# Conditioned transformer block with two SwiGLU feed-forwards and a recurrent mixer

A Trainium2 kernel in Tile, and a series of changes to it. Each change is traced through the code, then its result is given.

The kernel runs a feed-forward, a mixer and a last feed-forward over 256 tokens of width 2048, and forms its modulation and gate columns in `adac` one tile at a time through `ada_tile`. Weights are loaded as fp32, split by ScalarE and VectorE into high and low `F32R` parts, and multiplied by TensorE into PSUM banks. In `last_ffn` most of the work is a list of steps, each with an optional `prep`; `flow` issues preps until `AHEAD` = 3 split weights wait, then the step's matmuls, and runs the functions registered with `beside` after the prep of their index. `fast_group` builds one weight group from seven products per quad plus, with one quad, plain ones, following a plan string such as `S4`. Pools with tags such as `slot` (6 buffers), `row` (2), `raw` (4) and `x` (1) hold the tiles; Tile derives the waits from tile accesses, and `Pinned` keeps the instructions issued through it in code order.

## The inputs

The reference program's inputs, by name, type and shape:

~~~text
x: float32 [1, 256, 2048]
c: float32 [1, 2048]
w_ada: float32 [1, 2048, 18432]
b_ada: float32 [1, 18432]
ffn1_w13: float32 [1, 2048, 11264]
ffn1_w2: float32 [1, 5632, 2048]
w_in: float32 [1, 2048, 6152]
b_in: float32 [1, 6152]
mlstm_norm_g: float32 [1, 4, 256]
rg_conv_w: float32 [1, 4, 1024]
rg_conv_b: float32 [1, 1024]
rg_wa: float32 [1, 8, 128, 128]
rg_ba: float32 [1, 1024]
rg_wx: float32 [1, 8, 128, 128]
rg_bx: float32 [1, 1024]
rg_lambda: float32 [1, 1024]
w_out: float32 [1, 2048, 2048]
ffn2_w13: float32 [1, 2048, 11264]
ffn2_w2: float32 [1, 5632, 2048]
ln_g: float32 [1, 3, 2048]
ln_b: float32 [1, 3, 2048]
~~~

## The kernel

This version passes the check below. Parts that the changes do not touch are left out, as marked.

~~~python
from contextlib import ExitStack, contextmanager
from itertools import chain
import numpy as np
import concourse.bass as bass
import concourse.tile as tile
from concourse import mybir
from concourse._compat import with_exitstack
from concourse.masks import make_identity
F32 = mybir.dt.float32
F32R = mybir.dt.float32r
AF = mybir.ActivationFunctionType
ALU = mybir.AluOpType
P = 128
D = 2048
S = 256
KT = D // P
NT = S // P
DFF = 5632
NFF = DFF // P
H = 4
DH = 256
CW = 4
RG_C = 8.0
ALPHA = float(2.0 ** 0.25)
EPS = 1e-5
GRP = 8
STAGES = (3, 4, 4, 5)
RAMP = 24
KEPT = 3
EARLY = ((0, 0), (0, 1), (1, 0), (1, 1))
RAMP_RATE = (1.0, 0.8, 1.0, 0.6)
FFN1_RATE = 0.88
MIX_RATE = 0.5
SLOT = 2176
DOUBLE = ()
BY_DMA = ()
AHEAD = 3
S4 = "P1 t X t P5 X P6 P3 X P7 P2 G P4 G X V V"
S2 = "P1 t G t P5 X P6 P3 G P7 P2 X P4 V V"
D6 = "P1 t X t P5 X P6 P3 X P7 P1 P2 X P5 P4 X P6 P3 P2 X P7 P4"
class Held:
    def __init__(self, tile):
        self.tile = tile
    def __getitem__(self, key):
        if isinstance(self.tile, list):
            p, t, c = key
            return self.tile[t][p, c]
        return self.tile[key]
@with_exitstack
def block_kernel(ctx: ExitStack, tc: tile.TileContext, a: dict, out: bass.AP):
    nc = tc.nc
    cst = ctx.enter_context(tc.tile_pool(name="cst", bufs=1))
    big = ctx.enter_context(tc.tile_pool(name="big", bufs=1))
    wp = ctx.enter_context(tc.tile_pool(name="wp", bufs=1))
    psp = ctx.enter_context(tc.tile_pool(name="psp", bufs=8, space=bass.MemoryType.PSUM))
    sm = ctx.enter_context(tc.tile_pool(name="sm", bufs=4))
    ph = ctx.enter_context(tc.tile_pool(name="ph", bufs=1))
    def slot(name, dtype=F32):
        return ph.tile([P, SLOT], dtype, tag="slot", bufs=6, name=name)
    def spare():
        return [slot(w, F32R)[:, 0:2048] for w in ("sh", "sl")]
    def bank(name):
        return psp.tile([P, 512], F32, tag="ps", name=name)
# ... lines 64 to 66 left out
    def raw_tile(name):
        n_raw[0] += wide[0]
        if wide[0] and n_raw[0] % 3 == 0:
            return slot(name)[:, 0:D]
        return wp.tile([P, 2048], F32, tag="raw", bufs=4, name=name)
    credit = [0.0, 0.0]
    fine = [False]
    def load(src, name, into=None, raw=None):
        tick()
        if raw is None:
            raw = raw_tile("r" + name)
        queue().dma_start(raw, src)
        return raw, name, into
    def split(tile, act, low):
        raw, name, into = tile
        hi, lo = into() if into else [wp.tile([P, 2048], F32R, tag=w, bufs=3, name=w[0] + name) for w in ("hi", "lo")]
# ... lines 83 to 89 left out
    def load_w(src, name, into=None):
        return split(load(src, name, into), nc.scalar, nc.vector)
    def cut(t, w):
        return t[:, w] if len(t.shape) == 2 else t[:, w.start // P:w.stop // P, :]
    def like(ap, t):
        return ap if len(t.shape) == 2 else ap.rearrange("p (a b) -> p a b", b=P)
    class Pinned:
        def __init__(self, engine):
            self.engine = engine
            self.last = None
        def __getattr__(self, op):
            def issue(*args, **kw):
                self.last = getattr(self.engine, op)(*args, **kw)
                tc.keep_in_program_order(self.last)
                return self.last
            return issue
    V, A, G, T, Q = (Pinned(e) for e in (nc.vector, nc.scalar, nc.gpsimd, nc.tensor, nc.sync))
    def queue():
        return Q if wide[0] or fixed[0] else nc.sync
    @contextmanager
    def behind():
        with ExitStack() as stack:
            for e in (V, A, G):
                stack.enter_context(tc.issue_after(e.last.ins))
            yield
    ident = cst.tile([P, P], F32, name="ident")
    make_identity(nc, ident)
    mhalf = cst.tile([P, 1], F32, name="mhalf")
    nc.gpsimd.memset(mhalf, -0.5)
    def rows_of(ps, col):
        for k in range(4):
            T.matmul(ps[:, k * P:(k + 1) * P], col[:, k:k + 1].to_broadcast([P, P]), ident, start=True, stop=True)
    def idle(ps, n):
        for _ in range(n):
            T.matmul(ps[:, 0:P], ident, ident, start=True, stop=True)
    def row_tile(name):
        return big.tile([P, D], F32, tag="row", bufs=2, name=name)
    scb = row_tile("scb")
    sc = cst.tile([P, KT], F32, name="sc")
# ... lines 129 to 134 left out
    def tokens(name):
        return big.tile([P, NT, D], F32, tag="x", name=name)
    x = Held(tokens("x0"))
    u2 = big.tile([P, KT, 2, S], F32R, name="u2")
    uh, ul = u2[:, :, 0, :], u2[:, :, 1, :]
    badac = cst.tile([P, 3, 3, KT], F32, name="badac")
    adac = cst.tile([P, 3, 3, KT], F32, name="adac")
    modc = adac[:, :, 0:2, :]
    gate = Held(row_tile("gate0"))
    dr = ctx.enter_context(tc.tile_pool(name="dr", bufs=1, space=bass.MemoryType.DRAM))
    rowd = dr.tile([KT, P], F32, name="rowd")
    xd = dr.tile([P, NT, D], F32, name="xd")
    todo = list(enumerate(_ada_tiles()))
    def ada_tile(vec=nc.vector, parts=1, raw=None):
        i, (s, j, kt) = todo.pop(0)
        raw = raw_tile(f"ada{i}") if raw is None else raw
        base = badac[:, s, j, kt:kt + 1]
        cs = [slice(n * D // parts, (n + 1) * D // parts) for n in range(parts)]
        for c in cs:
            queue().dma_start(raw[:, c], a["w_ada"][i][:, c])
        for n, c in enumerate(cs):
            to = adac[:, s, j, kt:kt + 1] if n == parts - 1 else sc[:, n:n + 1]
            vec.tensor_tensor_reduce(raw[:, c], raw[:, c], scb[:, c], 1.0, base, ALU.mult, ALU.add, to)
            base = to
    def ada_until(s, j, kt):
        while any(key == (s, j, kt) for _, key in todo):
            ada_tile(V if wide[0] else nc.vector)
    def tick():
        credit[0] += credit[1]
        while todo and credit[0] >= 1.0:
            credit[0] -= 1.0
            ada_tile(V if wide[0] else nc.vector)
    def gate_rows(s, weight):
        ps = bank(f"adag{s}")
        nc.tensor.transpose(ps[0:KT, 0:P], adac[:, s, 2, :], ident)
        row = sm.tile([KT, P], F32, tag="grow", bufs=1, name=f"grow{s}")
        nc.scalar.mul(row, ps[0:KT, 0:P], weight)
        nc.gpsimd.dma_start(rowd, row)
        if s == 2:
            gate.tile = row_tile("gate2")
        nc.gpsimd.dma_start(gate[:, :], rowd.rearrange("a b -> (a b)").rearrange("(o n) -> o n", o=1).to_broadcast([P, D]))
    def rstd_of(var, name):
        v = sm.tile([P, 1], F32, tag="ve", name="ve" + name)
        nc.gpsimd.tensor_scalar_add(v, var, EPS)
        r = sm.tile([P, 1], F32, tag="rs", name="rs" + name)
        nc.gpsimd.tensor_tensor(r, v, mhalf, op=ALU.pow)
        return r
    def modulate(s, ns, k0, k, act=nc.scalar, vec=nc.vector, kept=None):
        for kt in range(k0, k0 + k, 2):
# ... lines 184 to 189 left out
            u = sm.tile([P, 2, S], F32, tag="u", bufs=2, name=f"u{s}_{kt}")
# ... lines 191 to 206 left out
    def both(k):
        return u2[:, k].rearrange("p w b -> p (w b)")
    def stat_u(ps, hl):
        hi, lo = hl
        for k in range(KT):
            nc.tensor.matmul(ps, hi[:, k * P:(k + 1) * P], both(k), start=k == 0, stop=False)
        for k in range(KT):
            nc.tensor.matmul(ps[:, 0:S], lo[:, k * P:(k + 1) * P], uh[:, k, :], start=False, stop=k == KT - 1)
    def mov_t(ps, hl, acth, actl, k0, t, first, last, pe=nc.tensor, **kw):
        hi, lo = hl
        tk = slice(t * P, (t + 1) * P)
# ... lines 218 to 223 left out
        return end
    def mov_u(ps, hl, k, t, first, last, between=lambda: None, both=True):
        hi, lo = hl
        tk = slice(t * P, (t + 1) * P)
# ... lines 228 to 235 left out
    def mov_low(ps, hl, k, t, last=False):
        o = like(ps, hl[0])
        for j in range(4):
            w = slice(j * 512, (j + 1) * 512)
            T.matmul(o, ul[:, 4 * k + j, t * P:(t + 1) * P], cut(hl[0], w), start=False, stop=last and j == 3)
    def mov_w(pss, hl, acth, actl, k0, first, last, pe=nc.tensor):
        for t in range(NT):
            end = mov_t(pss[t], hl, acth, actl, k0, t, first, last, pe)
        return end
    def half(t):
        return lambda: [u[:, :, t * P:(t + 1) * P] for u in (uh, ul)]
    def rows(k):
        return lambda: [u2[:, i:i + 4].rearrange("p a w b -> p (a w b)") for i in (k, k + 4)]
    def residual(s, t, n, y, sts, add=None):
        c = slice(n * 512, (n + 1) * 512)
        g = sm.tile([P, 512], F32, tag="gy", bufs=2, name=f"gy{s}{t}{n}")
# ... lines 252 to 255 left out
    def scale_x():
        for t in range(NT):
            A.mul(x[:, t, :], x[:, t, :], ALPHA)
    def rstd_in_order(var, nm, sign=1.0):
        v = sm.tile([P, 1], F32, tag="ve", name="ve" + nm)
        G.tensor_scalar(v, var, sign, EPS, op0=ALU.mult, op1=ALU.add)
        r = sm.tile([P, 1], F32, tag="rs", name="rs" + nm)
        G.tensor_tensor(r, v, mhalf, op=ALU.pow)
        return r
    def boundary(s, ps, hls, order, mm, sts, following, gated=False):
# ... lines 266 to 271 left out
        if following:
            late = [k for k in range(4) if k not in ready]
            fw.update((k, load(tiles[k], f"{nm}{k}")) for k in late)
            sbt = sm.tile([P, 2], F32, tag="sb", bufs=1, name=f"sb{s}")
# ... lines 276 to 282 left out
        def take(t, n):
            gy = ps[t, n]
            if not gated:
                gy = sm.tile([P, 512], F32, tag="gy", bufs=2, name=f"gy{s}{t}{n}")
# ... lines 287 to 292 left out
        def norm(t, early={}):
            mv = sm.tile([P, 2], F32, tag="mv", name=f"mvp{s}{t}")
            V.bn_aggr(mv, sts[t].rearrange("p a b -> p (a b)"))
            r = rstd_in_order(mv[:, 1:2], f"p{s}{t}")
            sq = sums[t] = sm.tile([P, 2, 4], F32, tag="sq", bufs=2, name=f"sq{s}{t}")
            if early:
                nm_ = sm.tile([P, 2], F32, tag="nb", name=f"nbn{s}{t}")
                A.mul(nm_[:, 0:1], mv[:, 0:1], -1.0)
                diag = sm.tile([P, 512], F32, tag="gy", bufs=2, name=f"dm{s}{t}")[:, 0:P]
# ... lines 302 to 309 left out
            for n in sorted(range(4), key=lambda n: n in early):
                c = cs[n]
                if following:
                    V.scalar_tensor_tensor(x[:, t, c], x[:, t, c], r, b[:, c], op0=ALU.mult, op1=ALU.add,
                                           accum_out=sq[:, 0, n:n + 1])
                    junk = sm.tile([P, 512], F32, tag="gy" if t else "u", bufs=2, name=f"junk{s}{t}{n}")
# ... lines 316 to 321 left out
            if following:
                tot = tots[t] = sm.tile([P, 4], F32, tag="tot", bufs=2, name=f"tot{s}{t}")
# ... lines 324 to 328 left out
                nm_ = sm.tile([P, 2], F32, tag="nb", name=f"nbn{s}{t}")
# ... lines 330 to 339 left out
        def turned(t, n, k):
            pt = bank(f"tu{s}{t}_{k}")
            for j in range(4):
                T.transpose(pt[:, j * P:(j + 1) * P], n[:, (4 * k + j) * P:(4 * k + j + 1) * P], ident)
            return pt
        def u_of(t, pt, k, u=None, js=range(4)):
            if u is None:
                u = sm.tile([P, 4, P], F32, tag="u", bufs=2, name=f"u{s}{t}_{k}")
# ... lines 348 to 357 left out
        def u_low(t, u, k):
            tk = slice(t * P, (t + 1) * P)
            V.tensor_sub(ul[:, 4 * k:4 * k + 4, tk], u, uh[:, 4 * k:4 * k + 4, tk].bitcast(F32))
        def whole_t(ps, raw, u, j, first, last):
            T.matmul(ps, u[:, j, :], raw[:, cs[j]], start=first, stop=last)
        def place(name):
            return [wp.tile([P, 2048], F32R, tag=w, bufs=3, name=w[0] + name) for w in ("hi", "lo")]
        def high(raw, hl, i0=0, i1=4):
            for c in cs[i0:i1]:
                A.copy(cut(hl[0], c), like(raw[:, c], hl[0]))
        def low(raw, hl):
            for c in cs:
                V.tensor_sub(cut(hl[1], c), like(raw[:, c], hl[1]), cut(hl[0], c).bitcast(F32))
        def warm(ps, col):
            T.matmul(ps, col.to_broadcast([P, P]), gate[:, 0:512], start=True, stop=True)
        def takes(t, ns):
            for n in ns:
                yield from take(t, n)
        def run(steps, m=100):
            for _ in range(m):
                if next(steps, steps) is steps:
                    return
# ... lines 380 to 402 left out
        left = [3 * len(order[1]) + 9]
        def go(m):
            run(other, m)
            left[0] -= m
# ... lines 407 to 423 left out
        def turn(t, n, k):
            pt[k] = turned(t, n, k)
# ... lines 426 to 433 left out
        us[0] = sm.tile([P, 4, P], F32, tag="u", bufs=2, name=f"u{s}0_0")
# ... lines 435 to 518 left out
    def new_stats(s):
        return [sm.tile([P, 4, 6], F32, tag="sts", bufs=2, name=f"sts{s}{t}") for t in range(NT)]
    def ffn(s, w13, w2, start, following):
# ... lines 522 to 529 left out
        def new_h(gi):
            hts[gi] = [slot(f"{w}{gi}", F32R)[:, 0:GRP * S].rearrange("p (a b) -> p a b", a=GRP) for w in ("hth", "htl")]
# ... lines 532 to 545 left out
        def swiglu(b, t, g, v):
            sg = sm.tile([P, 512], F32, tag="u", bufs=2, name=f"sg{s}{b}{t}")
            nc.scalar.activation(sg, g, AF.Silu)
            nc.vector.tensor_mul(sg, sg, v)
            to_turn.append((b, t, sg))
# ... lines 551 to 572 left out
        def ramp(ns):
# ... lines 574 to 577 left out
            for st, k in enumerate(STAGES):
# ... lines 579 to 585 left out
                def tile_of(i):
                    if i not in hls:
                        hls[i] = split(load(a["w13_r"][n_w + i], f"ra{n_w + i}"),
                                       A if first else nc.scalar, V if wide[0] else nc.vector)
                    return hls[i]
# ... lines 591 to 609 left out
                if first:
# ... lines 611 to 615 left out
                    def load_raw(j):
                        for c in (slice(0, 512), slice(512, 2048)):
                            nc.sync.dma_start(raws[j][:, c], a["w13_r"][j][:, c])
                    load_raw(0)
                    us = sm.tile([P, 2, S], F32, tag="u", bufs=2, name="u0_0"), sm.tile([P, 2, S], F32, tag="u", bufs=2, name="u0_2")
                    def first_u(kt):
                        u = us[kt // 2][:, kt % 2, :]
                        A.activation(u, u if kt else turned[0], AF.Identity,
                                     bias=modc[:, 0, 0, kt:kt + 1], scale=modc[:, 0, 1, kt:kt + 1])
                    def cast_u(kt):
                        u = us[kt // 2][:, kt % 2, :]
                        A.copy(uh[:, kt, :], u)
                        V.tensor_sub(ul[:, kt, :], u, uh[:, kt, :].bitcast(F32))
# ... lines 629 to 654 left out
                for b in range(RAMP // 4):
                    for p in range(2):
                        if b == RAMP // 4 - 1 and p == (k > 2) and not last:
                            k1 = k0 + k
                            tile_of(3 * k - 1)
                            wide[0] = st < len(STAGES) - 2
                            ahead = load(a["w13_r"][n_w + 3 * k], f"ra{n_w + 3 * k}")
                            unsplit = [] if first else None
                            if not first:
                                ahead = split(ahead, nc.scalar, V if wide[0] else nc.vector)
                            ada_until(0, 1, k1 + STAGES[st + 1] - 1)
# ... lines 666 to 669 left out
                        else:
                            pss = banks(b, p)
                            with ExitStack() as stack:
                                for m in made if b < 2 else ():
                                    stack.enter_context(tc.issue_after(m.ins))
                                if st == 1 and (b, p) == (0, 0):
                                    for j in range(k):
                                        for t in range(NT):
# ... lines 678 to 680 left out
                                else:
                                    end = products(b, p, pss, 0, k)
                                for i in range(k if first else 0, 0 if last else min(3 * k, ((2 * b + p + 3) * k + 3) // 4)):
                                    tile_of(i)
                        if b != KEPT:
                            for t in range(NT):
                                if first:
                                    A.copy(part[b, p][t], pss[t])
                                else:
                                    (nc.vector if last else V).tensor_add(part[b, p][t], part[b, p][t], pss[t])
                        if first and b < 2 and p:
                            tile_of(4 + b)
                        turn_one(end)
                    if last and b < 4:
                        g, v = (kept if b == KEPT else {p: part[b, p] for p in range(2)}).values()
                        for t in range(NT):
# ... lines 697 to 699 left out
        def g1(gi):
            grp = groups[gi]
            if gi == 2:
# ... lines 703 to 707 left out
                for t in range(NT):
                    swiglu(*to_make.pop(0))
                return
            if gi == 3:
# ... lines 712 to 716 left out
        def g2(gi):
            grp = groups[gi]
            hth, htl = hts[gi]
            nk = len(grp) // 4
            for n in range(4):
                c = slice(n * 512, (n + 1) * 512)
# ... lines 723 to 729 left out
                for t in range(NT):
                    if gi == 0:
                        evac.append(nc.scalar.copy(yacc[t][:, c], pss[t]))
                    else:
                        nc.vector.tensor_add(yacc[t][:, c], yacc[t][:, c], pss[t])
# ... lines 735 to 749 left out
        g2(0)
        for gi in range(2, len(groups)):
            g1(gi)
            if gi == len(groups) - 2:
                ada_until(s, 2, KT - 1)
                gate_rows(s, 0.5)
                credit[0] -= 2.0
            if gi == len(groups) - 1:
                credit[:] = 0.0, 0.0
                g2_kept(gi - 1)
            else:
                g2(gi - 1)
                if gi == len(groups) - 2:
                    for t in range(NT):
                        for n in range(4):
                            residual(s, t, n, yacc[t][:, n * 512:(n + 1) * 512], None)
        ada_until(s + 1, 1, KT - 1)
        hth, htl = hts[len(groups) - 1]
        credit[:] = 0.0, 0.0
        fine[0] = True
        hls = [load_w(w2[(NFF // 4 - 1) * 4 + n], f"w2{s}l{n}", (spare, half(0), half(1), None)[n]) for n in range(4)]
        boundary(s, ps_last, hls, ((0, 1, 2, 3), (3, 0, 1, 2)),
                 lambda ps, t, n: mov_t(ps, hls[n], hth, htl, 0, t, False, True), sts, following)
    def last_ffn(s, w13, w2):
        n_b = NFF // 4
        yacc = []
        sts = new_stats(s)
        hts, to_turn = {}, []
        steps, extras, n_prep = [], {}, [0]
        fixed[0] = True
        credit[:] = 0.0, 0.0
        def step(pe, prep=None, after=None):
            steps.append((pe, prep, after))
            n_prep[0] += prep is not None
        def beside(fs, at=0, every=1):
            for k, f in enumerate(fs):
                extras.setdefault(n_prep[0] + at + k * every, []).append(f)
        def flow():
            hls, late, n, m = {}, [], 0, 0
            for i, (pe, prep, after) in enumerate(steps):
                for f in late:
                    f()
                while n < len(steps) and (n <= i or len(hls) < AHEAD):
                    if steps[n][1]:
                        hls[n] = steps[n][1]()
                        for f in extras.get(m, ()):
                            f()
                        m += 1
                    n += 1
                pe(hls.pop(i, None))
                late = after() or [] if after else []
            for f in late:
                f()
        def fresh(src, name, raw=None):
            return load(src, name, None, raw)
        def halves(tile, w="", into=None):
            return split((tile[0], tile[1] + w, into), A, V)
        def turn():
            def pe(_):
                b, t, sg = to_turn.pop(0)
                if b not in hts:
                    h = slot(f"ht{b}", F32R)[:, 0:2048].rearrange("p (w a b) -> p w a b", w=2, a=4)
                    hts[b] = h[:, 0], h[:, 1]
                now.append((b, t, bank(f"th{b}{t}")))
                for j in range(4):
                    T.transpose(now[0][2][:, j * P:(j + 1) * P], sg[:, j * P:(j + 1) * P], ident)
            def after():
                b, t, ps = now.pop()
                hth, htl = hts[b]
                tk = slice(t * P, (t + 1) * P)
                ps = ps.rearrange("p (a b) -> p a b", a=4)
                A.copy(hth[:, :, tk], ps)
                V.tensor_sub(htl[:, :, tk], ps, hth[:, :, tk].bitcast(F32))
            now = []
            step(pe, None, after)
        def x_step(kg, n, pss, k, last, after=None):
            def pe(hl):
                if n not in pss:
                    pss[n] = [bank(f"py{kg}_{n}_{t}") for t in range(NT)]
                mov_w(pss[n], hl, *hts[kg], 0, not k, last, T)
            step(pe, lambda: halves(fresh(w2[kg * 4 + n], f"w2{s}_{kg}_{n}")), after)
        def x_steps(kgs, ns):
            pss = {}
            def evac(n):
                if not yacc:
                    yacc.extend(slot(f"yacc{t}")[:, 0:D] for t in range(NT))
                c = slice(n * 512, (n + 1) * 512)
                for t in range(NT):
                    if kgs[0] == 0:
                        A.copy(yacc[t][:, c], pss[n][t])
                    else:
                        V.tensor_add(yacc[t][:, c], yacc[t][:, c], pss[n][t])
            for n in ns:
                yield lambda n=n: x_step(kgs[0], n, pss, 0, False)
                yield lambda n=n: x_step(kgs[1], n, pss, 1, True, lambda: evac(n))
        def first_group(passed):
            pg, ps, hl0, _ = passed
            pv, sg = [ps], []
            def pe(hl, k):
                if not k:
                    pv.append(bank(f"fv{s}b1"))
                mov_w(pv, hl or hl0, uh, ul, k * 4, k == 0, k == 3, T)
            def silu():
                for t in range(NT):
                    sg.append(sm.tile([P, 512], F32, tag="u", bufs=2, name=f"sg{s}0{t}"))
                    A.activation(sg[t], pg[t], AF.Silu)
            def done():
                for t in range(NT):
                    V.tensor_mul(sg[t], sg[t], pv[t])
                    to_turn.append((0, t, sg[t]))
            for k in range(4):
                step(lambda hl, k=k: pe(hl, k), (lambda k=k: halves(fresh(w13[4 + k], f"fv{s}b{k}"))) if k else None,
                     {0: silu, 3: done}.get(k))
        def plain_group(b):
            pss, sg = {}, []
            def pe(hl, p, k):
                if not k:
                    pss[p] = [bank(f"f{'gv'[p]}{s}{b}{t}") for t in range(NT)]
                mov_w(pss[p], hl, uh, ul, k * 4, k == 0, k == 3, T)
            def silu():
                for t in range(NT):
                    sg.append(sm.tile([P, 512], F32, tag="u", bufs=2, name=f"sg{s}{b}{t}"))
                    A.activation(sg[t], pss[0][t], AF.Silu)
            def done():
                for t in range(NT):
                    V.tensor_mul(sg[t], sg[t], pss[1][t])
                    to_turn.append((b, t, sg[t]))
            for p in range(2):
                for k in range(4):
                    step(lambda hl, p=p, k=k: pe(hl, p, k),
                         lambda p=p, k=k: halves(fresh(w13[8 * b + 4 * p + k], f"f{'gv'[p]}{s}_{b}{k}")),
                         (silu, done)[p] if k == 3 else None)
                    if not p and k in (1, 2):
                        turn()
        def sums(q, to):
            f = []
            def add(t):
                if not t:
                    f.append(raw_tile(f"sums{q}").rearrange("p (a b) -> p a b", b=P))
                tk, k = slice(t * P, (t + 1) * P), slice(8 * q, 8 * q + 8)
                V.tensor_add(f[0][:, 8 * t:8 * t + 8, :], uh[:, k, tk].bitcast(F32), ul[:, k, tk].bitcast(F32))
            def mix(half):
                a11, a12, a21, a22 = (f[0][:, 4 * i:4 * i + 4, :] for i in range(4))
                if not half:
                    V.tensor_sub(a22, a21, a22)
                    V.tensor_sub(a21, a21, a11)
                else:
                    V.tensor_sub(a11, a22, a11)
                    V.tensor_add(a12, a12, a11)
                    ws[q] = to()
                    A.copy(ws[q][0], f[0])
            def low():
                V.tensor_sub(ws[q][1], f[0], ws[q][0].bitcast(F32))
            def both():
                add(0)
                add(1)
            return [both, lambda: mix(0), lambda: mix(1), low]
        def in_x():
            both = big.tile([P, 2, KT, P], F32R, tag="x", name="ws0")
            return both[:, 0], both[:, 1]
        def in_slot():
            return [t.rearrange("p (a b) -> p a b", b=P) for t in (
                slot("ws1", F32R)[:, 0:2048], big.tile([P, D], F32R, tag="row", bufs=2, name="ws1l"))]
        def fast_group(b, quads, xs, plan, row_c):
            i = 8 * b
            single = quads == 1
            dma = b in BY_DMA
            W, f, ps, seen_, done, made = {}, {}, {}, {}, {}, set()
            uses = {"2": quads + 2 * single, "4": quads + 2 * single, "5": quads, "3": quads}
            u = uh, ul
            def part(key, hl, h, k0, t, first, last, again=False):
                if first and key not in ps or (key == "1" and first):
                    ps[key] = bank(f"f{key}{b}")
                mov_t(ps[key], hl, *h, k0, t, first, last, T, skip_group_check=again)
            def normal(key, hl, h, k0, t):
                seen_[key] = n = seen_.get(key, 0) + 1
                part(key, hl, h, k0, t, n == 1, n == uses[key])
            def raw(q, k, row=False):
                n = f"fw{s}_{b}{2 * q + k}"
                return fresh(w13[i + 2 * q + k], n, row_tile(n) if row else None)
            def keep(key, tag, q, bk="1"):
                if q == 0:
                    f[key] = sm.tile([P, 512], F32, tag=tag, bufs=2, name=f"f{key}{s}{b}")
# ... lines 933 to 935 left out
            def end(w, q):
                later = []
                done[w] = done.get(w, 0) + 1
                if w == "P1":
                    keep("1", "u", q)
                elif w == "P6":
                    keep("2", "gy", q)
                elif w == "P7":
                    keep("3", "u", q)
                    if q:
                        V.tensor_add(f["5"], f["5"], f["3"])
                elif w == "P5" and q == quads - 1:
                    keep("5", "gy", 0, "5")
                elif w == "P3" and q:
                    V.tensor_add(f["2"], f["2"], f["5"])
                    V.tensor_add(f["2"], f["2"], ps["3"])
                elif w == "V" and q:
                    V.tensor_add(f["2"], f["2"], ps["5"])
                    V.tensor_add(f["5"], f["5"], ps["1"])
                for t, (key, g, v, first, last) in enumerate((("2", "1", "2", "P1", "P3"), ("4", "3", "5", "P7", "P7"))):
                    if ("g", t) not in made and seen_.get(key) == uses[key] and done.get(first) == quads:
                        made.add(("g", t))
                        V.tensor_add(f[g], f[g], ps[key])
                        A.activation(f[g], f[g], AF.Silu)
                    if ("g", t) in made and t not in made and done.get("V" if single else last) == (2 if single else quads):
                        made.add(t)
                        def product(t=t, g=g, v=v):
                            V.tensor_mul(f[g], f[g], f[v])
                            to_turn.append((b, t, f[g]))
                        later.append(product)
                return later
            def prep(w, q):
                if w == "P1":
                    W["a", q] = raw(q, 0, q == 0)
                    return halves(W["a", q])
                if w == "P5":
                    W["c", q] = raw(q, 4, row_c)
                    a, c = W["a", q], W["c", q]
                    V.tensor_sub(a[0], c[0], a[0])
                    hl = halves(a, "p")
                    if dma:
                        G.dma_start(c[0], w13[i + 2 * q + 5], accum_op=ALU.add)
                    return hl
                if w == "P6":
                    W["d", q] = raw(q, 5, q == 1)
                    a, d = W["a", q], W["d", q]
                    V.scalar_tensor_tensor(a[0], a[0], -1.0, d[0], op0=ALU.mult, op1=ALU.subtract)
                    hl = halves(a, "q")
                    if dma:
                        G.dma_start(a[0], w13[i + 2 * q + 1], accum_op=ALU.add)
                    return hl
                if w == "P3":
                    return halves(W["d", q])
                if w == "P7":
                    c, d = W["c", q], W["d", q]
                    if not dma:
                        V.tensor_add(c[0], c[0], d[0])
                    return halves(c, "q")
                if w == "P2":
                    W["b", q] = raw(q, 1)
                    return halves(W["b", q])
                if w == "P4":
                    a = W["a", q]
                    if not dma:
                        V.tensor_add(a[0], a[0], W["b", q][0])
                    return halves(a, "r")
                return halves(fresh(w13[i + {"G": 2, "V": 6}[w] + q], f"fw{s}_{b}{w}{q}"))
            def pe(w, q, hl):
                ku = 8 * q
                if w == "P1":
                    part("1", hl, u, ku, 0, True, True)
                elif w == "P5":
                    normal("5", hl, ws[q], 12, 0)
                elif w == "P6":
                    part("1", hl, ws[q], 0, 0, False, True, True)
                elif w == "P3" and single:
                    part("5", hl, ws[q], 4, 0, False, False, True)
                elif w == "P3":
                    normal("3", hl, ws[q], 4, 0)
                elif w == "P7":
                    part("1", hl, ws[q], 8, 0, False, True, True)
                elif w == "P2":
                    normal("2", hl, u, ku + 4, 0)
                elif w == "P4":
                    normal("4", hl, u, ku + 4, 1)
                elif w == "G":
                    for t in range(NT):
                        normal("24"[t], hl, u, 8 + 4 * q, t)
                elif w == "V":
                    for t in range(NT):
                        part("51"[t], hl, u, 8 + 4 * q, t, False, q == 1, True)
            count = {}
            for w in plan.split():
                if w == "X":
                    next(xs)()
                elif w == "t":
                    turn()
                else:
                    q = count.get(w, 0)
                    count[w] = q + 1
                    step(lambda hl, w=w, q=q: pe(w, q, hl), lambda w=w, q=q: prep(w, q), lambda w=w, q=q: end(w, q))
        def gated_sum(t):
            def go():
                for n in range(4):
                    c = slice(n * 512, (n + 1) * 512)
                    V.tensor_mul(yacc[t][:, c], yacc[t][:, c], gate[:, c])
                G.dma_start(yacc[t], xd[:, t, :], accum_op=ALU.add)
                if t == NT - 1:
                    x.tile = yacc
            return go
        def ada():
            ada_tile(V, raw=slot(f"ada{len(todo)}")[:, 0:D])
        ws = {}
        def scaled(t):
            def go():
                ada()
                A.mul(x[:, t, :], x[:, t, :], ALPHA)
                if t == NT - 1:
                    G.dma_start(xd, x.tile)
            return go
        beside([scaled(0), scaled(1), ada, ada, ada, *sums(0, in_x), ada, ada])
        first_group(nxt.pop())
        plain_group(1)
        beside([ada] * 9, 3, 3)
        for b in range(2, n_b - 1, 2):
            kgs = (b - 2, b - 1)
            if b in DOUBLE:
                xs = x_steps(kgs, range(4))
                fast_group(b, 2, xs, D6, False)
                fast_group(b + 1, 1, xs, S2, False)
            else:
                xs = x_steps(kgs, range(4))
                for i in range(2):
                    fast_group(b + i, 1, xs, S4, b > 2 and not DOUBLE)
            if b == 2 and DOUBLE:
                beside(sums(1, in_slot), -4)
        beside([lambda: gate_rows(s, 0.5)], -4)
        beside([gated_sum(0), gated_sum(1)], 4, 2)
        kgs = tuple(range(n_b - 3, n_b))
        pss, hls = {}, {}
        def gated(k, into=None):
            tile = fresh(w2[kgs[k] * 4 + 3], f"w2{s}l{k}")
            for c in range(0, D, 512):
                V.tensor_mul(tile[0][:, c:c + 512], tile[0][:, c:c + 512], gate[:, 1536:])
            hls[k] = halves(tile, "", into)
        def into_x(n):
            c = slice(n * 512, (n + 1) * 512)
            for t in range(NT):
                g = sm.tile([P, 512], F32, tag="gy", bufs=2, name=f"gy{s}{t}{n}")
                V.tensor_mul(g, pss[n][t], gate[:, c])
                V.tensor_add(x[:, t, c], x[:, t, c], g)
                V.bn_stats(sts[t][:, n, :], x[:, t, c])
        def end_steps():
            for n, k in ((0, 0), (0, 1), (1, 0), (1, 1), (0, 2), (1, 2), (2, 0), (2, 1), (2, 2)):
                yield lambda n=n, k=k: x_step(kgs[k], n, pss, k, k == 2, (lambda: into_x(n)) if k == 2 else None)
        es = end_steps()
        fast_group(n_b - 1, 1, es, S2, False)
        for i, e in enumerate(es):
            e()
            if i < 2:
                turn()
        beside([lambda: gated(1, half(0)), lambda: gated(2, half(1))], -4, 2)
        flow()
        fine[0] = True
        gated(0)
        fixed[0] = False
        def last(ps, t, n):
            for i in range(3):
                end = mov_t(ps, hls[i], *hts[kgs[i]], 0, t, i == 0, i == 2)
            return end
        boundary(s, {}, hls, ((3,), (3,)), last, sts, None, True)
    def log1p_exp_neg(dst, src, z, q):
        nc.vector.scalar_tensor_tensor(z, src, -1.0, src, op0=ALU.mult, op1=ALU.max)
        nc.scalar.activation(z, z, AF.Exp, scale=-1.0)
        nc.vector.tensor_scalar_add(q, z, 2.0)
        nc.vector.reciprocal(q, q)
        nc.vector.tensor_mul(z, z, q)
        nc.vector.tensor_mul(q, z, z)
        nc.vector.tensor_scalar_mul(dst, q, 1.0 / 17)
        for k in (15, 13, 11, 9, 7, 5, 3):
# ... lines 1116 to 1118 left out
    bq = cst.tile([P, 33], F32, name="bq")
    rgp = cst.tile([P, 8, 8], F32, name="rgp")
    spt = cst.tile([P, 5, 8], F32, name="spt")
# ... lines 1122 to 1129 left out
    def mixer(following):
        s = 1
        def v8(tile):
            return tile[:, 0:8 * S].rearrange("p (a b) -> p a b", a=8)
        def causal():
            nc.gpsimd.memset(msk, 0.0)
            nc.gpsimd.affine_select(out=msk, in_=msk, compare_op=ALU.is_ge, fill=-1e30, base=0,
                                    pattern=[[1, S]], channel_multiplier=-1)
        def proj(i0, n, dst, after=None):
            for i in range(n):
# ... lines 1140 to 1142 left out
                nc.vector.tensor_add(dst[:, i, -S:], dst[:, i, -S:], ps[:, S:])
                if after and i in after:
                    after[i]()
        def brow(src, c, name):
            r = sm.tile([P, 512], F32, tag="gy", bufs=2, name=name)
            nc.scalar.dma_start(r, src[:, c].to_broadcast([P, 512]))
            return r
        for n in range(2):
            c = slice(n * 512, (n + 1) * 512)
            w = [a["w_vo"][8 + n * 4 + k] for k in range(4)]
            if n == 0:
                passed = nxt.pop()
                pss = passed[0]
                credit[:] = -2.0, MIX_RATE
# ... lines 1157 to 1169 left out
        hl = wp.tile([P, 2048], F32R, tag="hi", bufs=3, name="hif").rearrange("p (a b) -> p a b", b=P)
# ... lines 1171 to 1182 left out
        gcol = sm.tile([P, 64], F32, tag="gcol", bufs=1, name="gcol")[:, 0:8]
        emc = sm.tile([P, 8], F32, tag="emc", bufs=1, name="emc")
# ... lines 1185 to 1196 left out
        def gate_cols():
# ... lines 1198 to 1201 left out
            nc.vector.tensor_copy(gcol, pcol[:, 0:8])
            nc.scalar.activation(emc, pcol[:, 8:16], AF.Exp, scale=-1.0)
        xrt = slot("xr")
        xr = xrt[:, 0:8 * (S + 3)].rearrange("p (a b) -> p a b", a=8)
# ... lines 1206 to 1223 left out
        def recurrence():
            for n in range(0, 8, 2):
# ... lines 1226 to 1230 left out
                sq = sm.tile([P, 2, S], F32, tag="u", bufs=2, name=f"sq{n}")
# ... lines 1232 to 1238 left out
        def rg_out():
            for n in range(0, 8, 2):
                b = slice(n, n + 2)
                t2 = sm.tile([P, 2, S], F32, tag="u", bufs=2, name=f"t2{n}")
# ... lines 1243 to 1291 left out
        def head_out(h, dw):
            for t in range(NT):
# ... lines 1294 to 1298 left out
                rd = sm.tile([P, 1], F32, tag="rd", name="rd" + nm)
# ... lines 1300 to 1303 left out
                st = sm.tile([P, 6], F32, tag="hst", name="hst" + nm)
                nc.vector.bn_stats(st, pn[:, 0:DH])
                mv = sm.tile([P, 2], F32, tag="hmv", name="hmv" + nm)
                nc.vector.bn_aggr(mv, st)
                ve = sm.tile([P, 1], F32, tag="hve", name="hve" + nm)
# ... lines 1309 to 1325 left out
        pss = {}
        def out_tile(n, k, first, last):
            if first:
                pss[n] = [bank(f"pw{n}{t}") for t in range(NT)]
# ... lines 1330 to 1335 left out
        for h in range(H):
            qt_ = sm.tile([P, 2, S], F32, tag="u", bufs=2, name=f"qt{h}")
# ... lines 1338 to 1362 left out
        def last(ps, t, n):
            for i, k in enumerate(order[t]):
                ah, al = (uh, ul) if k < 2 else (rh, rl)
                mov_t(ps, hls[k], ah, al, k % 2 * 4, t, i == 0, i == 3)
        boundary(s, {}, hls, ((3,), (3,)), last, sts, following)
    def start():
# ... lines 1369 to 1374 left out
        def silu_rows():
            n = next(rows)
            A.copy(scb[:, n * 512:(n + 1) * 512], c_rows[n])
# ... lines 1378 to 1381 left out
        for t in range(NT):
            st = sm.tile([P, 4, 6], F32, tag="st", name=f"stx{t}")
            for n in range(4):
                V.bn_stats(st[:, n, :], x[:, t, n * 512:(n + 1) * 512])
            mv = sm.tile([P, 2], F32, tag="mv", name=f"mvx{t}")
            V.bn_aggr(mv, st.rearrange("p a b -> p (a b)"))
            r = rstd_of(mv[:, 1:2], f"x{t}")
            nb = sm.tile([P, 1], F32, tag="nb", name=f"nbx{t}")
# ... lines 1390 to 1403 left out
        def rest():
            c = slice(STAGES[0] * P, D)
            for t in range(NT):
                r, nb = mom[t]
                A.activation(n0[t][:, c], x[:, t, c], AF.Identity, bias=nb, scale=r)
# ... lines 1409 to 1414 left out
def _ada_tiles():
    out = [(0, j, kt) for kt in range(KT) for j in range(2)] + [(0, 2, kt) for kt in range(KT)]
    out += [(1, j, kt) for kt in range(KT) for j in range(2)] + [(1, 2, kt) for kt in range(KT)]
    out += [(2, j, kt) for kt in range(KT) for j in range(2)] + [(2, 2, kt) for kt in range(KT)]
    return out
def _cols(w):
    k, n = w.shape
    return np.ascontiguousarray(w.reshape(k // P, P, n // P, P).transpose(2, 1, 0, 3)).reshape(n // P, P, k)
def _rows(w):
    k, n = w.shape
    return np.ascontiguousarray(w.reshape(k // 512, 4, P, n // 512, 512).transpose(0, 3, 2, 1, 4)).reshape(
        k // 512, n // 512, P, 2048)
def _chan(v):
    return np.ascontiguousarray(v.reshape(-1, P).T)
# ... lines 1429 to 1472 left out
def kernel(**inputs):
# ... lines 1474 to 1477 left out
    aps = {k[3:]: nc.dram_tensor(k, v.shape, mybir.dt.from_np(v.dtype), kind="ExternalInput").ap()
           for k, v in arrays.items()}
    o = nc.dram_tensor("out_dram", (S, D), F32, kind="ExternalOutput").ap()
# ... lines 1481 to 1485 left out
~~~

## The check

Each version is built for the chip and then run in the instruction-level simulator with its race detector on. The run must end, and the outputs must be finite and agree with the reference within bounds. A version can fail by a data race (a PSUM bank conflict among them), a semaphore race, a deadlock, NaN or inf, wrong values, a read of memory that it has not written, or a refusal by the build. The simulator fills memory that was never written with NaN and refuses most reads of bytes that still belong to an earlier tile. Tile gives a tile its slot at its first write; tiles of one tag take their slots in the order in which the code first writes them, while other ready work may be reordered; a deadlock over slots is found when the kernel is built.

## Change 1, to the kernel above

~~~diff
--- before.py
+++ after.py
@@ -32,8 +32,8 @@
 FFN1_RATE = 0.88
 MIX_RATE = 0.5
 SLOT = 2176
-DOUBLE = ()
-BY_DMA = ()
+DOUBLE = (4, 6, 8)
+BY_DMA = DOUBLE
 AHEAD = 3
 S4 = "P1 t X t P5 X P6 P3 X P7 P2 G P4 G X V V"
 S2 = "P1 t G t P5 X P6 P3 G P7 P2 X P4 V V"
@@ -783,7 +783,7 @@
             n_prep[0] += prep is not None
         def beside(fs, at=0, every=1):
             for k, f in enumerate(fs):
-                extras.setdefault(n_prep[0] + at + k * every, []).append(f)
+                extras[n_prep[0] + at + k * every] = f
         def flow():
             hls, late, n, m = {}, [], 0, 0
             for i, (pe, prep, after) in enumerate(steps):
@@ -792,8 +792,7 @@
                 while n < len(steps) and (n <= i or len(hls) < AHEAD):
                     if steps[n][1]:
                         hls[n] = steps[n][1]()
-                        for f in extras.get(m, ()):
-                            f()
+                        extras.get(m, lambda: None)()
                         m += 1
                     n += 1
                 pe(hls.pop(i, None))
~~~

The change sets `DOUBLE` and `BY_DMA` to `(4, 6, 8)` and makes `extras` hold one function per prep index instead of a list. Two things are to be checked: whether the `slot` and `row` tags have buffers for `ws1` and `ws1l` beside the tiles then live, and whether no two `beside` calls, `sums(1, in_slot)` at `-4` included, give the same index.

`slot` has 6 buffers. From group 4 on, `ws1` stands beside `yacc0`, `yacc1` and at most three `ht` tiles. `ht5` is first written in group 6, after the eighth `X` of groups 4 and 5 has ended the use of `ht2` and `ht3`. In `row`, group 3's `a` is last read at prep 36 and `scb` by an earlier `ada`, before `low` writes `ws1l` at 40. The buffers suffice.

`first_group` has 3 preps and `plain_group(1)` 8, so `beside([ada] * 9, 3, 3)` fills 14, 17, up to 38. `S4` has 15 preps; two groups bring `n_prep` to 41, and `sums(1, in_slot)` at -4 takes 37 to 40. At 38 the assignment replaces the ninth `ada` by `mix(0)`.

The kernel above pops `todo` sixteen times here, so at least sixteen tiles wait; now fifteen pops run, and with `credit` at zero `tick` adds none. The list is popped from the front, so `(2, 2, 15)` stays. Its `adac` column is never written, and `gate_rows` transposes it into row 15 of `adag2` as NaN.

Verdict: it produces NaN or inf.

Result: the version produced NaN or inf.

~~~text
NonfiniteError: adag2_12117 has 128 nan elements, 6.25%
~~~

## Change 2, to the kernel above

~~~diff
--- before.py
+++ after.py
@@ -775,31 +775,29 @@
         yacc = []
         sts = new_stats(s)
         hts, to_turn = {}, []
-        steps, extras, n_prep = [], {}, [0]
+        steps, extras = [], []
         fixed[0] = True
         credit[:] = 0.0, 0.0
         def step(pe, prep=None, after=None):
             steps.append((pe, prep, after))
-            n_prep[0] += prep is not None
-        def beside(fs, at=0, every=1):
-            for k, f in enumerate(fs):
-                extras.setdefault(n_prep[0] + at + k * every, []).append(f)
         def flow():
-            hls, late, n, m = {}, [], 0, 0
+            hls, late, n = {}, [], 0
             for i, (pe, prep, after) in enumerate(steps):
                 for f in late:
                     f()
                 while n < len(steps) and (n <= i or len(hls) < AHEAD):
                     if steps[n][1]:
                         hls[n] = steps[n][1]()
-                        for f in extras.get(m, ()):
-                            f()
-                        m += 1
+                        if extras and extras[0]:
+                            extras.pop(0)()
+                        elif extras:
+                            extras.pop(0)
                     n += 1
                 pe(hls.pop(i, None))
                 late = after() or [] if after else []
             for f in late:
                 f()
+            steps.clear()
         def fresh(src, name, raw=None):
             return load(src, name, None, raw)
         def halves(tile, w="", into=None):
@@ -1034,6 +1032,8 @@
                     q = count.get(w, 0)
                     count[w] = q + 1
                     step(lambda hl, w=w, q=q: pe(w, q, hl), lambda w=w, q=q: prep(w, q), lambda w=w, q=q: end(w, q))
+        def spill():
+            G.dma_start(xd, x.tile)
         def gated_sum(t):
             def go():
                 for n in range(4):
@@ -1046,17 +1046,12 @@
         def ada():
             ada_tile(V, raw=slot(f"ada{len(todo)}")[:, 0:D])
         ws = {}
-        def scaled(t):
-            def go():
-                ada()
-                A.mul(x[:, t, :], x[:, t, :], ALPHA)
-                if t == NT - 1:
-                    G.dma_start(xd, x.tile)
-            return go
-        beside([scaled(0), scaled(1), ada, ada, ada, *sums(0, in_x), ada, ada])
+        scale = [lambda t=t: A.mul(x[:, t, :], x[:, t, :], ALPHA) for t in range(NT)]
+        first = sums(0, in_x)
+        extras += [ada, scale[0], scale[1], spill, ada, ada, ada, ada, *first[:2], ada, *first[2:]]
         first_group(nxt.pop())
         plain_group(1)
-        beside([ada] * 9, 3, 3)
+        extras += [None if k % 3 else ada for k in range(30)]
         for b in range(2, n_b - 1, 2):
             kgs = (b - 2, b - 1)
             if b in DOUBLE:
@@ -1067,10 +1062,16 @@
                 xs = x_steps(kgs, range(4))
                 for i in range(2):
                     fast_group(b + i, 1, xs, S4, b > 2 and not DOUBLE)
-            if b == 2 and DOUBLE:
-                beside(sums(1, in_slot), -4)
-        beside([lambda: gate_rows(s, 0.5)], -4)
-        beside([gated_sum(0), gated_sum(1)], 4, 2)
+            if b == 2:
+                flow()
+                while todo:
+                    ada()
+                extras.clear()
+                if DOUBLE:
+                    extras += sums(1, in_slot)
+        flow()
+        gate_rows(s, 0.5)
+        extras[:] = [None, None, None, None, gated_sum(0), None, gated_sum(1)]
         kgs = tuple(range(n_b - 3, n_b))
         pss, hls = {}, {}
         def gated(k, into=None):
@@ -1094,7 +1095,7 @@
             e()
             if i < 2:
                 turn()
-        beside([lambda: gated(1, half(0)), lambda: gated(2, half(1))], -4, 2)
+        extras += [None] * (16 - len(extras)) + [lambda: gated(1, half(0)), None, lambda: gated(2, half(1))]
         flow()
         fine[0] = True
         gated(0)
~~~

The change turns `extras` into a list popped once per prep, splits `scaled` into separate entries, and runs `flow()` three times. Two things are to be checked: whether every `ada`, `sums` and `gated_sum` entry runs before its result is read, given `extras.clear()` and the prep counts, and whether `spill` reads `x.tile` after both scalings and before `ws0` takes its slot.

The first list has 13 entries, six of them `ada`; the `range(30)` list adds ten, the last at 13 + 27 = 40. The first `flow()` covers 3 + 8 + 30 = 41 preps and pops entries 0 to 40. `extras.clear()` drops two `None`, and `while todo:` drains any remaining tile. `gate_rows` stands after the second `flow()`, so all of `adac[:, 2, 2, :]` is written before it.

`low`, entry 12, fills `ws[0][1]` before the matmuls of group 2's `P5`, prep 13. The third `flow()` has 13 + 7 = 20 preps: `gated_sum` runs at 4 and 6, on a `yacc` that the second completed, and `gated` at 16 and 18. `into_x(0)` follows the step of prep 15, when `x.tile` is already `yacc`.

`scale` stands at entries 1 and 2 and `spill` at 3. The copy reads the whole `x.tile`, so Tile orders it after both `A.mul` writes. `ws0` has tag `x` with one buffer and is first written by `A.copy` in `mix(1)`, entry 11; it gets the slot only once that copy has released it.

Verdict: it passes the check.

Result: the version passed the check.

## Change 3, to the kernel above

~~~diff
--- before.py
+++ after.py
@@ -783,7 +783,7 @@
             n_prep[0] += prep is not None
         def beside(fs, at=0, every=1):
             for k, f in enumerate(fs):
-                extras.setdefault(n_prep[0] + at + k * every, []).append(f)
+                extras[n_prep[0] + at + k * every] = f
         def flow():
             hls, late, n, m = {}, [], 0, 0
             for i, (pe, prep, after) in enumerate(steps):
@@ -792,8 +792,7 @@
                 while n < len(steps) and (n <= i or len(hls) < AHEAD):
                     if steps[n][1]:
                         hls[n] = steps[n][1]()
-                        for f in extras.get(m, ()):
-                            f()
+                        extras.get(m, lambda: None)()
                         m += 1
                     n += 1
                 pe(hls.pop(i, None))
~~~

The change makes `beside` store a single function at each prep index, where it appended to a list, and `flow` call that one function. Two things are to be checked: whether all the index ranges passed to `beside` with `DOUBLE` empty are disjoint, and whether every remaining `ada` has filled its column of `adac` before `gate_rows(s, 0.5)` reads it.

The first `beside` has 11 functions at 0 to 10. `first_group` adds 3 preps and `plain_group(1)` 8, so the nine `ada` go to 14, 17, up to 38. Each `S4` plan has 15 preps, four of them `X`; eight groups raise `n_prep` from 11 to 131. `gate_rows` goes to 127 and `gated_sum` to 135 and 137. `S2` adds 13 preps and the seven steps left in `es` add 7, giving 151, so `gated` lands at 147 and 149. With `DOUBLE` empty, `sums(1, in_slot)` is never registered. No index occurs twice, and a single function per index loses nothing.

`scaled(0)` and `scaled(1)` each call `ada`, the first list holds five more, and nine follow: sixteen pops. `_ada_tiles` ends with the sixteen `(2, 2, kt)` tiles; the kernel above makes the same sixteen pops and passes, so these are the tiles that wait. The last pop is at prep 38. `gate_rows` is issued at 127, and Tile orders its transpose after the reductions that wrote `adac[:, 2, 2, :]`.

Verdict: it passes the check.

Result: the version passed the check.

## Change 4, to the kernel above

~~~diff
--- before.py
+++ after.py
@@ -32,8 +32,8 @@
 FFN1_RATE = 0.88
 MIX_RATE = 0.5
 SLOT = 2176
-DOUBLE = ()
-BY_DMA = ()
+DOUBLE = (4, 6, 8)
+BY_DMA = DOUBLE
 AHEAD = 3
 S4 = "P1 t X t P5 X P6 P3 X P7 P2 G P4 G X V V"
 S2 = "P1 t G t P5 X P6 P3 G P7 P2 X P4 V V"
~~~

The change sets `DOUBLE` and `BY_DMA` to `(4, 6, 8)`, so those groups run plan `D6` with two quads and accumulating DMAs. Two things are to be checked: whether `slot`, `row` and `raw` have buffers for `ws1`, `ws1l` and the longer-lived weight tiles in write order, and whether each `accum_op` DMA into `c[0]` or `a[0]` falls between the right reads of it.

`sums(1, in_slot)` sits at preps 37 to 40; index 38 also holds an `ada`, and `append` keeps both. `ws1` is first written at 39 and, with `yacc0`, `yacc1` and at most three `ht` tiles, makes at most six in `slot`; `ht5` comes in group 6, after the eighth `X` has finished with `ht2` and `ht3`. In `row`, `scb` is last read at 38 and `ws1l` is written at 40. Beside it `D6` keeps one tile: quad 0's `a` until the first `P4`, then quad 1's `d`. `gate2` comes at 136, after group 8 has made the last use of `ws1l`. In `raw`, at most two tiles, `c` and `d` or `a` and `c`, are needed by a later prep than the one that loads them, out of four.

`P5` reads `c[0]` in `V.tensor_sub` before `G.dma_start` adds tile 5 of that quad, which is `d`; the next reader is `P7`, which skips its own add. `P6` splits `a` before the DMA adds `b`; the next reader is `P4`, which also skips its add. Tile tracks these accesses, so each DMA waits for the earlier reads and the later split for its completion. `G` is GpSimd, the only issuer that the Trainium skill's page "DMA: Bandwidth & Descriptors" allows for accumulation.

Verdict: it passes the check.

Result: the version passed the check.
